# A change to a kernel

A Trainium2 kernel in raw Bass. Each change is traced through the code before it is run; then its result is given, and at the end why.

## The inputs

From the reference program:

~~~python
D_MODEL = 2048
BATCH = 1
SEQ = 256
DEPTH = 1
MEM_LEN = 256
HEAD_DIM = 128
DIFF_HEADS = 8
DIFF_HALF = HEAD_DIM // 2
DIFF_WIDTH = DIFF_HEADS * HEAD_DIM
MOBA_HEADS = 8
MOBA_WIDTH = MOBA_HEADS * HEAD_DIM
D_MIX = DIFF_WIDTH + MOBA_WIDTH
IN_COLS = 3 * DIFF_WIDTH + 3 * MOBA_WIDTH + D_MIX
MOBA_BLOCK = 256
MOBA_TOPK = 3
MOBA_Q_CHUNK = 32
DENSE_Q_BLOCK = 128
MEM_HEADS = 4
MEM_WIDTH = MEM_HEADS * HEAD_DIM
EPS = 1e-6
SPLITS = [DIFF_WIDTH, 2 * DIFF_WIDTH, 3 * DIFF_WIDTH,
          3 * DIFF_WIDTH + MOBA_WIDTH, 3 * DIFF_WIDTH + 2 * MOBA_WIDTH,
          3 * DIFF_WIDTH + 3 * MOBA_WIDTH]
kernel_name = "hybrid_diffattn_moba_gated_memxattn"
_drawn_inputs = setup_inputs
def setup_inputs(seed: int = 0) -> dict:
    key = jax.random.key(seed)
    ks = jax.random.split(key, 16)
    f32 = jnp.float32
    def w(k, shape, fan_in):
        return jax.random.normal(k, shape, f32) * fan_in ** -0.5
    def gain(k, shape):
        return 1.0 + 0.02 * jax.random.normal(k, shape, f32)
    return {
        "x": jax.random.normal(ks[0], (BATCH, SEQ, D_MODEL), f32),
        "mem": jax.random.normal(ks[1], (BATCH, MEM_LEN, D_MODEL), f32),
        "norm_mix_g": gain(ks[2], (DEPTH, D_MODEL)),
        "w_in": w(ks[3], (DEPTH, D_MODEL, IN_COLS), D_MODEL),
        "lambda_q1": 0.1 * jax.random.normal(ks[4], (DEPTH, DIFF_HALF), f32),
        "lambda_k1": 0.1 * jax.random.normal(ks[5], (DEPTH, DIFF_HALF), f32),
        "lambda_q2": 0.1 * jax.random.normal(ks[6], (DEPTH, DIFF_HALF), f32),
        "lambda_k2": 0.1 * jax.random.normal(ks[7], (DEPTH, DIFF_HALF), f32),
        "subln_g": gain(ks[8], (DEPTH, HEAD_DIM)),
        "w_out": w(ks[9], (DEPTH, D_MIX, D_MODEL), D_MIX),
        "norm_mem_g": gain(ks[10], (DEPTH, D_MODEL)),
        "mem_norm_g": gain(ks[11], (DEPTH, D_MODEL)),
        "w_q_mem": w(ks[12], (DEPTH, D_MODEL, MEM_WIDTH), D_MODEL),
        "w_kv_mem": w(ks[13], (DEPTH, D_MODEL, 2 * MEM_WIDTH), D_MODEL),
        "w_o_mem": w(ks[14], (DEPTH, MEM_WIDTH, D_MODEL), MEM_WIDTH),
        "final_g": gain(ks[15], (D_MODEL,)),
    }
def setup_inputs(seed=0):
    import zlib
    import numpy as np
    out = dict(_drawn_inputs(seed))
    spreads = {}
    factors = {'norm_mix_g': 4.109,
     'lambda_k1': 5.593,
     'lambda_q2': 5.852,
     'subln_g': 8.0,
     'norm_mem_g': 8.0,
     'mem_norm_g': 8.0,
     'final_g': 2.744}
    for name, (base, spread) in spreads.items():
        noise = np.random.default_rng([zlib.crc32(name.encode()), seed]).standard_normal(out[name].shape)
        drawn = base * np.exp(spread * noise) if base else spread * noise
        out[name] = __import__('jax').numpy.asarray(drawn.astype(out[name].dtype))
    for name, factor in factors.items():
        out[name] = (out[name] * factor).astype(out[name].dtype)
    return out
~~~

## The kernel

This version passes the check below. Parts that the changes do not touch are left out, as marked.

~~~python
from contextlib import ExitStack
import concourse.bass as bass
from concourse import mybir
F32 = mybir.dt.float32
F32R = mybir.dt.float32r
I32 = mybir.dt.int32
ACT = mybir.ActivationFunctionType
ALU = mybir.AluOpType
AX = mybir.AxisListType
P = 128
SEQ = 256
DM = 2048
NT = SEQ // P
KO = DM // P
COLS = 512
GK = 4
NG = KO // GK
HEADS = 8
PAIRS = 2 * HEADS // 2
KIND_PAIRS = HEADS // 2
HALF_D = P // 2
PAIR_HALVES = 4 * NG
SPLITS = 4
RAW = 8
EPS = 1e-6
LAM_INIT = 0.2
MASKED = -3.0e38
DIFF_SCALE = float(HALF_D) ** -0.5
HEAD_SCALE = float(P) ** -0.5
RSQRT_SEED = float(0x5F3759DF)
RSQRT_STEPS = 10
class Kind:
    def __init__(self, name, maps, scale, first_pair):
        self.name, self.maps, self.scale, self.first_pair = name, maps, scale, first_pair
        self.diff = maps == 2
DIFF = Kind("diff", 2, DIFF_SCALE, 0)
MOBA = Kind("moba", 1, HEAD_SCALE, KIND_PAIRS)
TAIL = ([("out", 0, g) for g in range(3)] + [("out", 1, g) for g in range(3)]
# ... lines 39 to 42 left out
WO_HALF0 = 2 * len(TAIL)
TAIL_GROUP0 = PAIRS * 2 * NG
TAIL_HALF0 = 2 * TAIL_GROUP0
STREAM = [(what, n, g, hf) for what, n, g in TAIL for hf in range(2)] + [
    ("wo", n, 0, hf) for n in range(4) for hf in range(2)]
BLOCKS = ([("x", 0, 4), ("x", 1, 6), ("x", 2, 4), ("x", 3, 6)]
          + [("mem", 0, 4), ("mem", 1, 6), ("x1", 0, 4), ("mem", 2, 6), ("mem", 3, 4),
             ("x1", 1, 4), ("x1", 2, 4), ("x1", 3, 4)])
BLOCK_AFTER = {5: 4, 6: 5, 8: 6, 9: 7, 10: 8, 11: 9, 14: 10, 19: 11}
WO_PIECES = (((0, 512, 2), (512, 512, 3), (1024, 512, 4), (1536, 512, 5)),
             ((0, 512, 0), (512, 512, 1), (1024, 512, 6), (1536, 256, 7), (1792, 256, 2)))
X_PARTS = ((0, 256), (256, 512), (512, 1024), (1024, 1536), (1536, 2048))
WARM_UP = (5, 4, 2)
def done_at(what, n, g):
    return TAIL_HALF0 + 2 * (TAIL.index((what, n, g)) + 1)
def wait(engine, semaphore, value):
    if isinstance(value, int) and value <= 0:
        return
    engine.wait_ge(semaphore, value)
def program(nc, x, mem, norm_mix_g, w_in, lambda_q1, lambda_k1, lambda_q2, lambda_k2,
            subln_g, w_out, norm_mem_g, mem_norm_g, w_q_mem, w_kv_mem, w_o_mem, final_g, out):
    with ExitStack() as ctx:
        def sbuf(name, shape, dtype=F32):
            return ctx.enter_context(nc.sbuf_tensor(name, shape, dtype))
        def sem(name):
            return ctx.enter_context(nc.semaphore(name))
# ... lines 69 to 78 left out
        mems = sbuf("mems", [P, NT, DM])
# ... lines 80 to 83 left out
        probT = sbuf("probT", [P, 2, 3, P])
# ... lines 85 to 87 left out
        ident = sbuf("ident", [P, P])
# ... lines 89 to 96 left out
        final_gs = w_raw[:, 0:2].rearrange("p h k n -> p (h k n)")
        def carve(tensor, start, *shape):
            size = 1
            for s in shape:
                size *= s
            flat = tensor[:, start:start + size]
            if len(shape) == 1:
                return flat, start + size
            names = "abcd"[:len(shape)]
            view = flat.rearrange(f"p ({' '.join(names)}) -> p {' '.join(names)}",
                                  **{n: s for n, s in zip(names, shape)})
            return view, start + size
        qk_sum, at = carve(pool, 0, 4, SEQ)
        gate_sb, at = carve(pool, at, NT, 2 * P)
        sig_sb, at = carve(pool, at, NT, 2 * P)
        prob_sb, at = carve(pool, at, 2, 2, SEQ + P)
        y_sb, at = carve(pool, at, NT, 2 * P)
        junk, at = carve(pool, at, COLS)
        assert at <= 9 * COLS
        r_rows = y_sb[:, :, 0:P]
        junk_row, _ = carve(pool, 0, DM)
        lam_in, _ = carve(pool, DM, 4, HALF_D)
        lam_prod, _ = carve(pool, DM + 4 * HALF_D, 2, HALF_D)
        qm_sb, at = carve(pool, 0, NT, COLS)
        km_sb, at = carve(pool, at, NT, COLS)
        vm_sb = km_sb
        qmT_sb, at = carve(pool, at, 4, SEQ)
        kmT_sb, at = carve(pool, at, 4, SEQ)
        assert at <= 8 * COLS
        mem_flat = mems[:, :, :].rearrange("p t d -> p (t d)")
        pm_sb, at = carve(mem_flat, 0, NT, 4, SEQ)
        pmT_sb, at = carve(mem_flat, at, NT, 2, 4, P)
        result = mems
        def columns(start, *shape):
            return carve(small, start, *shape)
        x_sq, at = columns(0, NT)
        x_ms, at = columns(at, NT)
        r_x, at = columns(at, NT)
        neg_r_x, at = columns(at, NT)
        r_q = {}
        for kind in (DIFF, MOBA):
            r_q[kind.name], at = columns(at, NT)
        newton, at = columns(at, 4)
        neg_max, at = columns(at, 2, 2, 2)
        exp_sum, at = columns(at, 2, 2, 2)
        inv_sum1, at = columns(at, 2, 2)
        mix, at = columns(at, 2, 2)
        inv_sum0, at = columns(at, 2, 2)
        inv_sq, at = columns(at, 2, 2)
        o_sq, at = columns(at, 2, 2)
        o_ms, at = columns(at, 2, 2)
        r_o, at = columns(at, 2, 2)
        y_scale, at = columns(at, 2, 2)
        lam_dot, at = columns(at, 2)
        lam_exp, at = columns(at, 2)
        neg_lam, at = columns(at, 1)
        mem_sq4, at = columns(at, NT, 4)
        mem_sq, at = columns(at, NT)
        sub_gain, at = columns(at, 1)
        warm, at = columns(at, 1)
        x1_tot, at = columns(at, NT)
        x2_tot, at = columns(at, NT)
        mem_ms, at = columns(at, NT)
        r_mem, at = columns(at, NT)
        x1_sq, at = columns(at, NT, 4)
        x1_ms, at = columns(at, NT)
        r_x1, at = columns(at, NT)
        q_scale, at = columns(at, NT)
        neg_max_m, at = columns(at, NT, 4)
        sum_m, at = columns(at, NT, 4)
        inv_sum_m, at = columns(at, NT, 4)
        x2_sq, at = columns(at, NT, 5)
        x2_base, at = columns(at, NT)
        x2_ms, at = columns(at, NT)
        x2_half, at = columns(at, NT)
        r_x2, at = columns(at, NT)
        assert at <= 160
        ps = ctx.enter_context(nc.psum_tensor("ps", [P, 8, COLS], F32))
        x_loaded = [sem(f"x_loaded{n}") for n in range(len(X_PARTS))]
        mem_loaded = sem("mem_loaded")
# ... lines 177 to 213 left out
        silu_steps = sem("silu_steps")
        qkT_hi_ready = sem("qkT_hi_ready")
        qkT_ready = sem("qkT_ready")
        scores_made = sem("scores_made")
        logits_ready = sem("logits_ready")
        max_ready = sem("max_ready")
        exp_ready = sem("exp_ready")
        mix_steps = sem("mix_steps")
        attn_ready = sem("attn_ready")
        probT_made = sem("probT_made")
        probT_ready = sem("probT_ready")
        pv_made = sem("pv_made")
        o_summed = sem("o_summed")
        y_steps = {"diff": sem("y_steps_diff"), "moba": sem("y_steps_moba")}
        y_ready = sem("y_ready")
        yT_made = sem("yT_made")
        yT_hi_ready = sem("yT_hi_ready")
        yT_ready = sem("yT_ready")
        mem_summed = sem("mem_summed")
# ... lines 233 to 269 left out
        x_tiles = x[0].rearrange("(t p) d -> p t d", p=P)
        mem_tiles = mem[0].rearrange("(t p) d -> p t d", p=P)
        out_tiles = out[0].rearrange("(t p) d -> p t d", p=P)
        block = ctx.enter_context(nc.Block())
        @block.sync
        def _(sp):
            SLABS = {("diff", 0): (0, 1), ("diff", 1): (2, 6), ("moba", 0): (3, 4), ("moba", 1): (5, 7)}
            def load_pair_half(kind, pair, local, n):
                wait(sp, lo_made, PAIR_HALVES * pair + n - RAW + 1)
                for part, slab in enumerate(SLABS[kind.name, n // (2 * NG)]):
                    sp.dma_start(w_raw[:, n % RAW, :, part * 2 * P:(part + 1) * 2 * P],
                                 in_slabs[n % (2 * NG)][:, :, slab, bass.ds(2 * P * local, 2 * P)]
                                 ).then_inc(half_loaded[n % RAW], 16)
            def load_x(n):
                a, b = X_PARTS[n]
                sp.dma_start(xs[:, :, a:b], x_tiles[:, :, a:b]).then_inc(x_loaded[n], 16)
            load_x(0)
            for n in range(PAIR_HALVES):
                load_pair_half(DIFF, 0, 0, n)
                if n in (0, 1, 3, 5):
                    load_x((n + 1) // 2 + 1)
                if n == 5:
                    for row, vec in ((0, norm_mem_g), (KO, mem_norm_g)):
                        sp.dma_start(gains[row:row + KO, :], vec[0].rearrange("(k p) -> k p", p=P)
                                     ).then_inc(gains_loaded, 16)
                    sp.dma_start(gains[2 * KO:2 * KO + 1, :], subln_g).then_inc(gains_loaded, 16)
                if n == 6:
                    for i, vec in enumerate((lambda_q1, lambda_k1, lambda_q2, lambda_k2)):
                        sp.dma_start(lam_in[:, i], vec[0].partition_broadcast(P)).then_inc(lam_loaded, 16)
            with sp.Fori(1, KIND_PAIRS) as j:
                for n in range(PAIR_HALVES):
                    load_pair_half(DIFF, j, j, n)
            with sp.Fori(KIND_PAIRS, PAIRS) as j:
                for n in range(PAIR_HALVES):
                    load_pair_half(MOBA, j, j - KIND_PAIRS, n)
            sp.dma_start(mems[:, :, :], mem_tiles).then_inc(mem_loaded, 16)
            for i, (what, n, g, hf) in enumerate(STREAM):
                first_col = n * COLS + (COLS if what == "vm" else 0)
                sp.wait_ge(lo_made, TAIL_HALF0 + i - RAW + 1)
                for k in range(GK // 2):
                    sp.dma_start(w_raw[:, i % RAW, k], tail_groups[what][2 * g + hf][:, k, first_col:first_col + COLS]
                                 ).then_inc(half_loaded[i % RAW], 16)
            sp.wait_ge(lo_made, TAIL_HALF0 + WO_HALF0 + 2)
            sp.dma_start(final_gs, final_g.partition_broadcast(P)).then_inc(final_g_loaded, 16)
            sp.wait_ge(out_ready[0], 1)
            sp.dma_start(out_tiles[:, 0, :], result[:, 0, :]).then_inc(out_stored, 16)
            for i, (q, engine) in enumerate(((0, 0), (2, 1), (1, 0), (3, 1))):
                sp.wait_ge(out_ready[engine], (2, 1, 3, 2)[i])
                cols = slice(q * COLS, (q + 1) * COLS)
                sp.dma_start(out_tiles[:, 1, cols], result[:, 1, cols]).then_inc(out_stored, 16)
            sp.wait_ge(out_stored, 16 * 5)
        CONSTS = 2 + 2 * HEADS
        @block.gpsimd
        def _(pool_e):
            pool_e.memset(ident[:, :], 0.0).then_inc(ident_ready, 1)
            pool_e.memset(warm, 0.0).then_inc(warm_ready, 1)
            pool_e.iota(dist[:, :], pattern=[[1, SEQ]], base=-P, channel_multiplier=-1,
                        allow_small_or_imprecise_dtypes=True).then_inc(consts_ready, 1)
            pool_e.wait_ge(ident_ready, 1)
            pool_e.affine_select(out=ident[:, :], in_=ident[:, :], compare_op=ALU.not_equal, fill=1.0,
                                 base=0, pattern=[[-1, P]], channel_multiplier=1).then_inc(ident_ready, 1)
            pool_e.wait_ge(consts_ready, 1)
            pool_e.affine_select(out=dist[:, :], in_=dist[:, :], compare_op=ALU.is_ge, fill=MASKED,
                                 base=P, pattern=[[-1, SEQ]], channel_multiplier=1).then_inc(consts_ready, 1)
            for h in range(HEADS):
                for kind in range(2):
                    pool_e.memset(slopes[:, kind * HEADS + h:kind * HEADS + h + 1],
                                  2.0 ** (-8.0 * (h + 1) / HEADS)).then_inc(consts_ready, 1)
            def alibi_pair(j):
                wait(pool_e, max_ready, 2 * j)
                for u in range(2):
                    slope = slopes[:, bass.ds(2 * j + u, 1)].to_broadcast([P, SEQ])
                    pool_e.tensor_tensor(alibi[:, u], dist[:, :], slope, ALU.mult).then_inc(alibi_ready, 1)
            pool_e.wait_ge(consts_ready, CONSTS)
            alibi_pair(0)
            with pool_e.Fori(1, PAIRS) as j:
                alibi_pair(j)
        @block.tensor
        def _(pe):
            def half_group(half, slot, banks, hi, lo, k0, first, last):
                first_half = isinstance(half, int) and half == 0
                if first_half:
                    pe.wait_ge(first_lo, 1)
                else:
                    wait(pe, lo_made, half + 1)
                for k in range(GK // 2):
                    if first_half and k == 1:
                        pe.wait_ge(lo_made, 1)
                    for t in range(NT):
                        tok = slice(t * P, (t + 1) * P)
                        acc = ps[:, banks[t], :]
                        pe.matmul(acc, hi[:, k0 + k, tok], w_hi[:, slot, k], start=first and k == 0, stop=False)
                        pe.matmul(acc, hi[:, k0 + k, tok], w_lo[:, slot, k], start=False, stop=False)
                        m = pe.matmul(acc, lo[:, k0 + k, tok], w_hi[:, slot, k], start=False,
                                      stop=last and k == GK // 2 - 1)
                m.then_inc(half_done, 1)
            def keep_busy(count):
                with pe.Fori(0, count):
                    pe.matmul(ps[:, 2, 0:P], ident[:, :], ident[:, :], start=True, stop=True)
            def transpose_block(b):
                source, n, bank = BLOCKS[b]
                rows_of = {"x": xs, "mem": mems, "x1": xs}[source]
                before = [c for c in range(b) if BLOCKS[c][2] == bank]
                if source == "x" and n > 0:
                    pe.wait_ge(x_loaded[n + 1], 16)
                if source == "mem":
                    pe.wait_ge(mem_loaded, 16)
                if source == "x1":
                    pe.wait_ge(x1_ready, NT * (n + 1))
                if before:
                    pe.wait_ge(block_lo, 2 * (before[-1] + 1))
                for i in range(2):
                    if source == "x" and n == 0:
                        pe.wait_ge(x_loaded[i], 16)
                    for k in range(2):
                        for t in range(NT):
                            col = n * COLS + (2 * i + k) * P
                            m = pe.transpose(ps[:, bank + i, (k * NT + t) * P:(k * NT + t + 1) * P],
                                             rows_of[:, t, col:col + P], ident[:, :])
                    m.then_inc(block_made, 1)
                    if source == "x" and n == 0:
                        keep_busy(WARM_UP[1 + i])
            def project_qk(half, slot, k0, first, last):
# ... lines 393 to 397 left out
                for k in range(GK // 2):
# ... lines 399 to 408 left out
                    for c in range(4):
                        m = pe.matmul(ps[:, c, 0:SEQ], w_lo[:, slot, k, c * P:(c + 1) * P], aT_hi[:, k0 + k, :],
                                      start=False, stop=last and k == GK // 2 - 1)
                m.then_inc(half_done, 1)
            def attend_scores(n, a, kind):
                if n == 10:
                    pe.wait_ge(qkT_ready, 2 * a + 2)
                    for u in range(2):
                        parts = [slice(c * HALF_D, (c + 1) * HALF_D) if kind.diff else slice(0, P)
                                 for c in range(kind.maps)]
                        for lhs, rhs, first, last in ((qT_hi, 0, True, False), (qT_hi, 1, False, False),
                                                      (qT_lo, 0, False, True)):
                            for c, part in enumerate(parts):
                                pe.matmul(ps[:, 2 * u + c, 0:SEQ], lhs[part, u, P:SEQ], kT_parts[part, u, rhs],
                                          start=first, stop=last)
                        for c, part in enumerate(parts):
                            pe.matmul(ps[:, 2 * u + c, SEQ:2 * SEQ], qT_hi[part, u, 0:P],
                                      kT_parts[part, u, :, 0:P], start=True, stop=False)
                        for c, part in enumerate(parts):
                            m = pe.matmul(ps[:, 2 * u + c, SEQ + P:2 * SEQ], qT_lo[part, u, 0:P],
                                          kT_parts[part, u, 0, 0:P], start=False, stop=True)
                        m.then_inc(scores_made, 1)
                if n == 15:
                    wait(pe, yT_ready, a)
                    for u in range(2):
                        pe.wait_ge(attn_ready if kind.diff else exp_ready, 2 * a + u + 1)
                        for i, col in enumerate((SEQ, 0, P)):
                            m = pe.transpose(ps[:, 6 + u, i * P:(i + 1) * P], prob_sb[:, u, 0, col:col + P],
                                             ident[:, :])
                        m.then_inc(probT_made, 1)
            def attend_values(n, a):
                if n == 2:
                    pe.wait_ge(v_ready, 2 * a + 2)
                    for u in range(2):
                        pe.wait_ge(probT_ready, 2 * a + u + 1)
                        head = slice(u * P, (u + 1) * P)
                        for t, i, kt in ((0, 0, 0), (1, 1, 0), (1, 2, 1)):
                            m = pe.matmul(ps[:, 6 + u, t * P:(t + 1) * P], probT[:, u, i], v_sb[:, kt, head],
                                          start=kt == 0, stop=kt == t)
                        m.then_inc(pv_made, 1)
                if n == 7:
                    pe.wait_ge(y_ready, a + 1)
                    for u in range(2):
                        for t in range(NT):
                            m = pe.transpose(ps[:, 6, (u * NT + t) * P:(u * NT + t + 1) * P],
                                             y_sb[:, t, u * P:(u + 1) * P], ident[:, :])
                    m.then_inc(yT_made, 1)
            def pair_window(j, kind, first=False):
                for n in range(PAIR_HALVES):
                    within = n % (2 * NG)
# ... lines 459 to 464 left out
                    if n < PAIR_HALVES // 2:
                        if first:
                            pe.wait_ge(block_lo, n + 1)
                        project_qk(PAIR_HALVES * j + n, n % SPLITS, within * (GK // 2), within == 0,
                                   within == 2 * NG - 1)
                    else:
                        half_group(PAIR_HALVES * j + n, n % SPLITS, (4, 5), aT_hi, aT_lo, within * (GK // 2),
                                   within == 0, within == 2 * NG - 1)
# ... lines 473 to 489 left out
            pe.wait_ge(mix_gain_loaded, 16)
            pe.transpose(ps[:, 3, 0:KO], mix_gain[:, :], ident[0:KO, 0:KO]).then_inc(gainsT_made, 1)
            transpose_block(0)
            pair_window(0, DIFF, True)
# ... lines 494 to 501 left out
            for w, (what, n, g) in enumerate(TAIL):
                if (what, n, g) == ("out", 0, 0):
                    pe.wait_ge(max_ready, 2 * PAIRS)
                if (what, n, g) == ("out", 2, 0):
                    pe.wait_ge(x1_ready, NT * 1)
                if (what, n, g) == ("out", 3, 0):
                    pe.wait_ge(x1_ready, NT * 2)
                if what == "km" and g == 0:
                    pe.wait_ge(x1_ready, NT * 3)
                if what == "vm" and g == 0:
                    pe.wait_ge(x1_ready, NT * 4)
                if what == "qm":
                    b = BLOCKS.index(("x1", g, 4))
                    pe.wait_ge(block_lo, 2 * (max(b, BLOCKS.index(("mem", 2, 6))) + 1))
                hi, lo = operand[what]
                for hf in range(2):
                    if (what, n, g, hf) == ("out", 0, 3, 1):
                        pe.wait_ge(yT_ready, PAIRS)
                    k0 = (g * GK if what in ("out", "km", "vm") else 0) + hf * (GK // 2)
                    half_group(TAIL_HALF0 + 2 * w + hf, (2 * w + hf) % SPLITS, banks_of[what, n], hi, lo, k0,
                               g == 0 and hf == 0, g == NG - 1 and hf == 1)
                    if 2 * w + hf <= 7:
                        attend_values(2 * w + hf, PAIRS - 1)
                if w in BLOCK_AFTER:
                    transpose_block(BLOCK_AFTER[w])
                if (what, n, g) == ("km", 0, 2):
                    pe.wait_ge(qm_ready, NT)
                    for h in range(4):
                        for t in range(NT):
                            m = pe.transpose(ps[:, 4 + h // 2, ((h % 2) * NT + t) * P:((h % 2) * NT + t + 1) * P],
                                             qm_sb[:, t, h * P:(h + 1) * P], ident[:, :])
                        if h % 2:
                            m.then_inc(qmT_made, 1)
                if (what, n, g) == ("vm", 0, 0):
                    pe.wait_ge(km_ready, NT)
                    for h in range(4):
                        for t in range(NT):
                            m = pe.transpose(ps[:, 6 + h // 2, ((h % 2) * NT + t) * P:((h % 2) * NT + t + 1) * P],
                                             km_sb[:, t, h * P:(h + 1) * P], ident[:, :])
                        if h % 2:
                            m.then_inc(kmT_made, 1)
# ... lines 543 to 558 left out
            def memory_output(t):
                pe.wait_ge(pmT_ready[0], t + 1)
                pe.wait_ge(pmT_ready[1], t + 1)
                for h in range(4):
                    head = slice(h * P, (h + 1) * P)
                    for kb in range(2):
                        m = pe.matmul(ps[:, t, head], vm_sb[:, kb, head], pmT_sb[:, t, kb, h],
                                      start=kb == 0, stop=kb == 1)
                m.then_inc(omT_made, 1)
# ... lines 568 to 576 left out
                def split_rows(h):
                    half = 2 * (col // COLS) + h // 2
                    cols = slice(col % COLS, col % COLS + width)
                    if half < SPLITS:
                        return wo_hi[:, half, h % 2, cols], wo_lo[:, half, h % 2, cols]
                    return w_hi[:, half % SPLITS, h % 2, cols], w_lo[:, half % SPLITS, h % 2, cols]
# ... lines 583 to 601 left out
        def _(act):
            def split_hi(half, i, turn, tail=False):
                act.wait_ge(half_loaded[i % RAW], 32 * (turn + i // RAW + 1))
                raw = w_raw[:, i % RAW]
                if tail and i in range(WO_HALF0, WO_HALF0 + SPLITS):
                    act.activation(wo_hi[:, i - WO_HALF0], raw, ACT.Copy).then_inc(hi_made, 1)
                    return
                behind = 2 * SPLITS if tail and i >= WO_HALF0 else SPLITS
                wait(act, half_done, half - behind + 1)
                if isinstance(half, int) and half == 0:
                    act.activation(w_hi[:, 0, 0], raw[:, 0], ACT.Copy).then_inc(first_hi, 1)
                    act.activation(w_hi[:, 0, 1], raw[:, 1], ACT.Copy).then_inc(hi_made, 1)
                    return
                act.activation(w_hi[:, i % SPLITS], raw, ACT.Copy).then_inc(hi_made, 1)
            def block_hi_bank(b, i):
                source, n, bank = BLOCKS[b]
                first_gain = {"x": 0, "x1": KO, "mem": 2 * KO}[source]
                act.wait_ge(block_made, 2 * b + i + 1)
                for k in (2 * i, 2 * i + 1):
                    into = cT_hi[:, k] if source == "x1" else aT_hi[:, GK * n + k]
                    gain = first_gain + GK * n + k
                    m = act.activation(into, ps[:, bank + i, (k % 2) * SEQ:(k % 2 + 1) * SEQ], ACT.Identity,
                                       scale=gainsT[:, gain:gain + 1])
                m.then_inc(block_hi, 1)
            def chunk_b_out(a, t):
                gate = ps[:, 4 + t, 2 * P:4 * P]
                act.activation(sig_sb[:, t], gate, ACT.Exp, scale=neg_r_x[:, t:t + 1])
                act.activation(gate_sb[:, t], gate, ACT.Identity, scale=r_x[:, t:t + 1]).then_inc(gate_ready, 1)
                act.activation(v_sb[:, t], ps[:, 4 + t, 0:2 * P], ACT.Identity, scale=r_x[:, t:t + 1]
                               ).then_inc(v_ready, 1)
            def attend_scores(n, a, kind):
                if n == 8:
                    act.wait_ge(half_done, PAIR_HALVES * a + PAIR_HALVES // 2)
                    wait(act, qkT_ready, 2 * a)
                    act.activation(qk_sum, ps[:, 0:4, SEQ:2 * SEQ], ACT.Copy).then_inc(qk_side_ready, 1)
                if n == 9:
                    act.wait_ge(q_summed, a + 1)
                    act.activation(qT_hi[:, :, :], qk_sum[:, 0:2], ACT.Copy).then_inc(qkT_hi_ready, 1)
                    act.wait_ge(k_summed, a + 1)
                    act.activation(kT_parts[:, :, 0, :], qk_sum[:, 2:4], ACT.Copy).then_inc(qkT_hi_ready, 1)
                if n in (12, 13):
                    u = n - 12
                    act.wait_ge(max_ready, 2 * a + u + 1)
                    for c in range(kind.maps):
                        for t in (1, 0):
                            cols = slice(0, SEQ) if t == 1 else slice(SEQ, SEQ + P)
                            m = act.activation(prob_sb[:, u, c, cols], prob_sb[:, u, c, cols], ACT.Exp,
                                               bias=neg_max[:, u, t, c:c + 1],
                                               accum_out=exp_sum[:, c, u, t:t + 1])
                    m.then_inc(exp_ready, 1)
            def attend_values(n, a, kind):
                if n == 0:
                    act.wait_ge(half_done, PAIR_HALVES * (a + 1))
                    chunk_b_out(a, 0)
                    for u in range(2):
                        act.wait_ge(probT_made, 2 * a + u + 1)
                        act.activation(probT[:, u].rearrange("p i q -> p (i q)"), ps[:, 6 + u, 0:3 * P], ACT.Copy
                                       ).then_inc(probT_ready, 1)
                if n == 1:
                    chunk_b_out(a, 1)
                if n == 4 and kind.diff:
                    for u in range(2):
                        act.wait_ge(pv_made, 2 * a + u + 1)
                        for t in range(NT):
                            m = act.activation(junk[:, (2 * u + t) * P:(2 * u + t + 1) * P],
                                               ps[:, 6 + u, t * P:(t + 1) * P],
                                               ACT.Square, accum_out=o_sq[:, u, t:t + 1])
                        m.then_inc(o_summed, 1)
                if n == 10:
                    gain = sub_gain[:, 0:1] if kind.diff else 1.0
                    act.wait_ge(yT_made, a + 1)
                    act.activation(yT_hi[:, bass.ds(2 * a, 2), :], ps[:, 6, :].rearrange("p (u s) -> p u s", s=SEQ),
                                   ACT.Identity, scale=gain).then_inc(yT_hi_ready, 1)
            def pair_window(j, before, kind):
                for n in range(PAIR_HALVES):
                    split_hi(PAIR_HALVES * j + n + 2, n + 2, 2 * j)
                    attend_values(n, j - 1, before)
                    attend_scores(n, j, kind)
            act.dma_start(mix_gain[:, :], norm_mix_g[0].rearrange("(k p) -> k p", p=P)).then_inc(mix_gain_loaded, 16)
# ... lines 681 to 706 left out
            act.wait_ge(r_x_ready, 1)
            with act.Fori(1, KIND_PAIRS) as j:
                pair_window(j, DIFF, DIFF)
            pair_window(KIND_PAIRS, DIFF, MOBA)
            with act.Fori(KIND_PAIRS + 1, PAIRS) as j:
                pair_window(j, MOBA, MOBA)
            block_half = {2 * w + 2: b for w, b in BLOCK_AFTER.items()}
            for i in range(2 * len(TAIL)):
                split_hi(TAIL_HALF0 + i + 2, i + 2, 2 * PAIRS, True)
                if i <= 11:
                    attend_values(i, PAIRS - 1, MOBA)
                if i in block_half:
                    block_hi_bank(block_half[i], 0)
                if i - 1 in block_half:
                    block_hi_bank(block_half[i - 1], 1)
                if i in (17, 19, 27, 39):
                    n = {17: 0, 19: 1, 27: 2, 39: 3}[i]
                    act.wait_ge(x1_ready, NT * (n + 1))
                    for t in range(NT):
# ... lines 726 to 729 left out
                if i in range(28, 36):
                    t, q = (i - 28) // 4, i % 4
                    if i == 28:
                        act.wait_ge(mem_loaded, 16)
                    act.activation(junk[:, :], mems[:, t, q * COLS:(q + 1) * COLS], ACT.Square,
                                   accum_out=mem_sq4[:, t, q:q + 1]).then_inc(mem_summed, 1)
                    act.wait_ge(mem_summed, i - 27)
# ... lines 737 to 794 left out
        def _(dve):
            def split_lo(half, i, tail=False):
                over_yT = tail and i in range(WO_HALF0, WO_HALF0 + SPLITS)
                hi = wo_hi[:, i - WO_HALF0] if over_yT else w_hi[:, i % SPLITS]
                lo = wo_lo[:, i - WO_HALF0] if over_yT else w_lo[:, i % SPLITS]
                if isinstance(half, int) and half == 0:
                    dve.wait_ge(first_hi, 1)
                    dve.tensor_tensor(lo[:, 0], w_raw[:, 0, 0], hi[:, 0].bitcast(F32), ALU.subtract
                                      ).then_inc(first_lo, 1)
                    dve.wait_ge(hi_made, 1)
                    dve.tensor_tensor(lo[:, 1], w_raw[:, 0, 1], hi[:, 1].bitcast(F32), ALU.subtract
                                      ).then_inc(lo_made, 1)
                    return
                dve.wait_ge(hi_made, half + 1)
                dve.tensor_tensor(lo, w_raw[:, i % RAW], hi.bitcast(F32), ALU.subtract).then_inc(lo_made, 1)
            def block_lo_bank(b, i):
                source, n, bank = BLOCKS[b]
                first_gain = {"x": 0, "x1": KO, "mem": 2 * KO}[source]
                dve.wait_ge(block_hi, 2 * b + i + 1)
                for k in (2 * i, 2 * i + 1):
                    hi, lo = (cT_hi[:, k], cT_lo[:, k]) if source == "x1" else \
                             (aT_hi[:, GK * n + k], aT_lo[:, GK * n + k])
                    gain = first_gain + GK * n + k
                    m = dve.scalar_tensor_tensor(lo, ps[:, bank + i, (k % 2) * SEQ:(k % 2 + 1) * SEQ],
                                                 gainsT[:, gain:gain + 1], hi.bitcast(F32),
                                                 ALU.mult, ALU.subtract)
                m.then_inc(block_lo, 1)
            def rsqrt(y, a, scratch, steps, done):
                dve.tensor_scalar(y.bitcast(I32), a.bitcast(I32), -0.5, RSQRT_SEED, ALU.mult, ALU.add
                                  ).then_inc(steps, 1)
                for i in range(3):
                    dve.wait_ge(steps, done + 3 * i + 1)
                    dve.scalar_tensor_tensor(scratch, a, -0.5, y, ALU.mult, ALU.mult).then_inc(steps, 1)
                    dve.wait_ge(steps, done + 3 * i + 2)
                    dve.tensor_tensor(scratch, scratch, y, ALU.mult).then_inc(steps, 1)
                    dve.wait_ge(steps, done + 3 * i + 3)
                    dve.scalar_tensor_tensor(y, scratch, 1.5, y, ALU.add, ALU.mult).then_inc(steps, 1)
                dve.wait_ge(steps, done + RSQRT_STEPS)
            def silu_piece(a, i):
                t, half = i // 2, slice((i % 2) * P, (i % 2 + 1) * P)
                dve.wait_ge(gate_ready, 2 * a + t + 1)
                s, gate = sig_sb[:, t, half], gate_sb[:, t, half]
                dve.tensor_scalar(s, s, 1.0, None, ALU.add).then_inc(silu_steps, 1)
                dve.wait_ge(silu_steps, 12 * a + 3 * i + 1)
                dve.reciprocal(s, s).then_inc(silu_steps, 1)
                dve.wait_ge(silu_steps, 12 * a + 3 * i + 2)
                dve.tensor_tensor(gate, gate, s, ALU.mult).then_inc(silu_steps, 1)
            def attend_scores(n, a, kind):
# ... lines 843 to 857 left out
                if n in (11, 12):
# ... lines 859 to 871 left out
                    for i, (t, cols) in enumerate(((1, slice(0, SEQ)), (0, slice(SEQ, SEQ + P)))):
                        dve.wait_ge(logits_ready, 6 * a + 3 * u + i + 2)
                        m = dve.tensor_reduce(neg_max[:, u, t, 0:kind.maps], prob_sb[:, u, 0:kind.maps, cols],
                                              axis=AX.X, op=ALU.max, negate=True)
                    m.then_inc(max_ready, 1)
                if n in (13, 14) and kind.diff:
                    u = n - 13
                    dve.wait_ge(exp_ready, 2 * a + u + 1)
                    dve.reciprocal(inv_sum1[:, u], exp_sum[:, 1, u]).then_inc(mix_steps, 1)
                    dve.wait_ge(mix_steps, 4 * local + 2 * u + 1)
# ... lines 882 to 884 left out
                    for t, cols in ((1, slice(0, SEQ)), (0, slice(SEQ, SEQ + P))):
                        m = dve.scalar_tensor_tensor(prob_sb[:, u, 0, cols], prob_sb[:, u, 1, cols],
                                                     mix[:, u, t:t + 1], prob_sb[:, u, 0, cols],
                                                     ALU.mult, ALU.add)
                    m.then_inc(attn_ready, 1)
            def attend_values(n, a, kind):
                local = a - kind.first_pair
                if n in (1, 2, 3, 4):
                    silu_piece(a, n - 1)
                if n == 5:
                    steps = y_steps[kind.name]
                    if kind.diff:
                        done = local * (5 + RSQRT_STEPS)
                        dve.wait_ge(o_summed, 2 * local + 2)
                        dve.reciprocal(inv_sum0, exp_sum[:, 0]).then_inc(steps, 1)
                        dve.wait_ge(steps, done + 1)
                        dve.tensor_tensor(inv_sq, inv_sum0, inv_sum0, ALU.mult).then_inc(steps, 1)
                        dve.wait_ge(steps, done + 2)
                        dve.scalar_tensor_tensor(o_ms, o_sq, 1.0 / P, inv_sq, ALU.mult, ALU.mult
                                                 ).then_inc(steps, 1)
                        dve.wait_ge(steps, done + 3)
                        dve.tensor_scalar(o_ms, o_ms, EPS, None, ALU.add).then_inc(steps, 1)
                        dve.wait_ge(steps, done + 4)
                        flat = "p u t -> p (u t)"
                        rsqrt(r_o.rearrange(flat), o_ms.rearrange(flat), newton, steps, done + 4)
                        dve.tensor_tensor(y_scale, r_o, inv_sum0, ALU.mult).then_inc(steps, 1)
                        dve.wait_ge(steps, done + 5 + RSQRT_STEPS)
                    else:
                        dve.reciprocal(y_scale, exp_sum[:, 0]).then_inc(steps, 1)
                        dve.wait_ge(steps, local + 1)
                if n == 6:
                    dve.wait_ge(pv_made, 2 * a + 2)
                    dve.wait_ge(silu_steps, 12 * a + 12)
                    for u in range(2):
                        for t in range(NT):
                            head = slice(u * P, (u + 1) * P)
                            m = dve.scalar_tensor_tensor(y_sb[:, t, head], ps[:, 6 + u, t * P:(t + 1) * P],
                                                         y_scale[:, u, t:t + 1], gate_sb[:, t, head],
                                                         ALU.mult, ALU.mult)
                    m.then_inc(y_ready, 1)
                if n == 10:
                    gain = sub_gain[:, 0:1] if kind.diff else 1.0
                    hi = yT_hi[:, bass.ds(2 * a, 2), :]
                    lo = yT_lo[:, bass.ds(2 * a, 2), :]
                    dve.wait_ge(yT_hi_ready, a + 1)
                    dve.scalar_tensor_tensor(lo, ps[:, 6, :].rearrange("p (u s) -> p u s", s=SEQ), gain,
                                             hi.bitcast(F32), ALU.mult, ALU.subtract).then_inc(yT_ready, 1)
            def pair_window(j, before, kind):
                for n in range(PAIR_HALVES):
                    split_lo(PAIR_HALVES * j + n + 2, n + 2)
                    attend_values(n, j - 1, before)
                    attend_scores(n, j, kind)
            def row_rms(sums, ms, r, steps, extra):
                dve.tensor_scalar(ms, sums, 1.0 / DM, EPS, ALU.mult, ALU.add).then_inc(steps, 1)
                dve.wait_ge(steps, extra + 1)
                rsqrt(r, ms, newton[:, 0:NT], steps, extra + 1)
# ... lines 941 to 988 left out
                attend_scores(n, 0, DIFF)
            with dve.Fori(1, KIND_PAIRS) as j:
                pair_window(j, DIFF, DIFF)
            pair_window(KIND_PAIRS, DIFF, MOBA)
            with dve.Fori(KIND_PAIRS + 1, PAIRS) as j:
                pair_window(j, MOBA, MOBA)
            block_half = {2 * w + 2: b for w, b in BLOCK_AFTER.items()}
            for i in range(2 * len(TAIL)):
                split_lo(TAIL_HALF0 + i + 2, i + 2, True)
                if i <= 10:
                    attend_values(i, PAIRS - 1, MOBA)
                if i in block_half:
                    block_lo_bank(block_half[i], 0)
                if i - 1 in block_half:
                    block_lo_bank(block_half[i - 1], 1)
                if i in (14, 16, 26, 38):
                    n = {14: 0, 16: 1, 26: 2, 38: 3}[i]
                    dve.wait_ge(half_done, done_at("out", n, 3))
                    for t in range(NT):
# ... lines 1008 to 1069 left out
            for t in range(NT):
# ... lines 1071 to 1097 left out
                for i in range(3):
# ... lines 1099 to 1101 left out
                    dve.scalar_tensor_tensor(y, s, 1.5, y, ALU.add, ALU.mult
                                             ).then_inc(r_x2_steps if i < 2 else r_x2_ready, 1)
                dve.wait_ge(r_x2_ready, t + 1)
                dve.wait_ge(x2_gained, pieces)
# ... lines 1106 to 1108 left out
_INS = ["x", "mem", "norm_mix_g", "w_in", "lambda_q1", "lambda_k1", "lambda_q2", "lambda_k2",
        "subln_g", "w_out", "norm_mem_g", "mem_norm_g", "w_q_mem", "w_kv_mem", "w_o_mem", "final_g"]
def kernel(**inputs):
# ... lines 1112 to 1116 left out
    for name in _INS:
        a = np.ascontiguousarray(inputs[name])
        arrays[f"in_{name}"] = a
        args.append(nc.dram_tensor(f"in_{name}", a.shape, mybir.dt.from_np(a.dtype), kind="ExternalInput").ap())
    out = nc.dram_tensor("out", (1, SEQ, DM), F32, kind="ExternalOutput").ap()
# ... lines 1122 to 1125 left out
~~~

## The check

Each version is built for the chip and then run in the instruction-level simulator with its race detector on. The run must end, and the outputs must be finite and agree with the reference within bounds. A version can fail by a data race, a semaphore race, a deadlock, NaN or inf, wrong values, a read of memory that it has not written, or a refusal by the build. The simulator fills memory that was never written with NaN and refuses most reads of bytes that still belong to an earlier tile.

## Change 1, to the kernel above

~~~diff
--- before.py
+++ after.py
@@ -4,6 +4,7 @@
 F32 = mybir.dt.float32
 F32R = mybir.dt.float32r
 I32 = mybir.dt.int32
+U16 = mybir.dt.uint16
 ACT = mybir.ActivationFunctionType
 ALU = mybir.AluOpType
 AX = mybir.AxisListType
@@ -53,6 +54,8 @@
              ((0, 512, 0), (512, 512, 1), (1024, 512, 6), (1536, 256, 7), (1792, 256, 2)))
 X_PARTS = ((0, 256), (256, 512), (512, 1024), (1024, 1536), (1536, 2048))
 WARM_UP = (5, 4, 2)
+TURN_AT = (9, 10)
+MEM_LOAD_AT = 13
 def done_at(what, n, g):
     return TAIL_HALF0 + 2 * (TAIL.index((what, n, g)) + 1)
 def wait(engine, semaphore, value):
@@ -127,6 +130,10 @@
         pm_sb, at = carve(mem_flat, 0, NT, 4, SEQ)
         pmT_sb, at = carve(mem_flat, at, NT, 2, 4, P)
         result = mems
+        prob_planes, at = carve(mem_flat, 0, 2, SEQ + P)
+        prob_planes = prob_planes.bitcast(U16)
+        probT_planes, at = carve(mem_flat, at, 2, SEQ + P)
+        probT_planes = probT_planes.bitcast(U16)
         def columns(start, *shape):
             return carve(small, start, *shape)
         x_sq, at = columns(0, NT)
@@ -220,7 +227,8 @@
         exp_ready = sem("exp_ready")
         mix_steps = sem("mix_steps")
         attn_ready = sem("attn_ready")
-        probT_made = sem("probT_made")
+        planes_ready = sem("planes_ready")
+        planes_turned = [sem("planes_turned0"), sem("planes_turned1")]
         probT_ready = sem("probT_ready")
         pv_made = sem("pv_made")
         o_summed = sem("o_summed")
@@ -283,6 +291,11 @@
             def load_x(n):
                 a, b = X_PARTS[n]
                 sp.dma_start(xs[:, :, a:b], x_tiles[:, :, a:b]).then_inc(x_loaded[n], 16)
+            def turn_probabilities(a, u):
+                sp.wait_ge(planes_ready, 2 * a + u + 1)
+                sp.nop(nofuse=True)
+                sp.dma_start_transpose(probT_planes[:, u].rearrange("p (i q) -> p i q", q=P), prob_planes[:, u]
+                                       ).then_inc(planes_turned[u], 16)
             load_x(0)
             for n in range(PAIR_HALVES):
                 load_pair_half(DIFF, 0, 0, n)
@@ -299,16 +312,24 @@
             with sp.Fori(1, KIND_PAIRS) as j:
                 for n in range(PAIR_HALVES):
                     load_pair_half(DIFF, j, j, n)
+                    if n in TURN_AT:
+                        turn_probabilities(j - 1, n - TURN_AT[0])
             with sp.Fori(KIND_PAIRS, PAIRS) as j:
                 for n in range(PAIR_HALVES):
                     load_pair_half(MOBA, j, j - KIND_PAIRS, n)
-            sp.dma_start(mems[:, :, :], mem_tiles).then_inc(mem_loaded, 16)
+                    if n in TURN_AT:
+                        turn_probabilities(j - 1, n - TURN_AT[0])
             for i, (what, n, g, hf) in enumerate(STREAM):
                 first_col = n * COLS + (COLS if what == "vm" else 0)
                 sp.wait_ge(lo_made, TAIL_HALF0 + i - RAW + 1)
                 for k in range(GK // 2):
                     sp.dma_start(w_raw[:, i % RAW, k], tail_groups[what][2 * g + hf][:, k, first_col:first_col + COLS]
                                  ).then_inc(half_loaded[i % RAW], 16)
+                if i in TURN_AT:
+                    turn_probabilities(PAIRS - 1, i - TURN_AT[0])
+                if i == MEM_LOAD_AT:
+                    sp.wait_ge(probT_ready, 2 * PAIRS)
+                    sp.dma_start(mems[:, :, :], mem_tiles).then_inc(mem_loaded, 16)
             sp.wait_ge(lo_made, TAIL_HALF0 + WO_HALF0 + 2)
             sp.dma_start(final_gs, final_g.partition_broadcast(P)).then_inc(final_g_loaded, 16)
             sp.wait_ge(out_ready[0], 1)
@@ -340,10 +361,19 @@
                 for u in range(2):
                     slope = slopes[:, bass.ds(2 * j + u, 1)].to_broadcast([P, SEQ])
                     pool_e.tensor_tensor(alibi[:, u], dist[:, :], slope, ALU.mult).then_inc(alibi_ready, 1)
+            def merge_probabilities(a):
+                for u in range(2):
+                    pool_e.wait_ge(planes_turned[u], 16 * a + 16)
+                    pool_e.nop(nofuse=True)
+                    pool_e.tensor_copy(probT[:, u].rearrange("p i q -> p (i q)").bitcast(U16)
+                                       .rearrange("p (c h) -> p h c", h=2),
+                                       probT_planes[:, u].rearrange("p (h c) -> p h c", h=2)).then_inc(probT_ready, 1)
             pool_e.wait_ge(consts_ready, CONSTS)
             alibi_pair(0)
             with pool_e.Fori(1, PAIRS) as j:
                 alibi_pair(j)
+                merge_probabilities(j - 1)
+            merge_probabilities(PAIRS - 1)
         @block.tensor
         def _(pe):
             def half_group(half, slot, banks, hi, lo, k0, first, last):
@@ -428,25 +458,18 @@
                             m = pe.matmul(ps[:, 2 * u + c, SEQ + P:2 * SEQ], qT_lo[part, u, 0:P],
                                           kT_parts[part, u, 0, 0:P], start=False, stop=True)
                         m.then_inc(scores_made, 1)
-                if n == 15:
+            def attend_values(n, a):
+                if n == 4:
                     wait(pe, yT_ready, a)
-                    for u in range(2):
-                        pe.wait_ge(attn_ready if kind.diff else exp_ready, 2 * a + u + 1)
-                        for i, col in enumerate((SEQ, 0, P)):
-                            m = pe.transpose(ps[:, 6 + u, i * P:(i + 1) * P], prob_sb[:, u, 0, col:col + P],
-                                             ident[:, :])
-                        m.then_inc(probT_made, 1)
-            def attend_values(n, a):
-                if n == 2:
                     pe.wait_ge(v_ready, 2 * a + 2)
                     for u in range(2):
                         pe.wait_ge(probT_ready, 2 * a + u + 1)
                         head = slice(u * P, (u + 1) * P)
-                        for t, i, kt in ((0, 0, 0), (1, 1, 0), (1, 2, 1)):
+                        for t, i, kt in ((0, 2, 0), (1, 0, 0), (1, 1, 1)):
                             m = pe.matmul(ps[:, 6 + u, t * P:(t + 1) * P], probT[:, u, i], v_sb[:, kt, head],
                                           start=kt == 0, stop=kt == t)
                         m.then_inc(pv_made, 1)
-                if n == 7:
+                if n == 9:
                     pe.wait_ge(y_ready, a + 1)
                     for u in range(2):
                         for t in range(NT):
@@ -520,7 +543,7 @@
                     k0 = (g * GK if what in ("out", "km", "vm") else 0) + hf * (GK // 2)
                     half_group(TAIL_HALF0 + 2 * w + hf, (2 * w + hf) % SPLITS, banks_of[what, n], hi, lo, k0,
                                g == 0 and hf == 0, g == NG - 1 and hf == 1)
-                    if 2 * w + hf <= 7:
+                    if 2 * w + hf <= 9:
                         attend_values(2 * w + hf, PAIRS - 1)
                 if w in BLOCK_AFTER:
                     transpose_block(BLOCK_AFTER[w])
@@ -649,17 +672,22 @@
                                                bias=neg_max[:, u, t, c:c + 1],
                                                accum_out=exp_sum[:, c, u, t:t + 1])
                     m.then_inc(exp_ready, 1)
+                if n in (14, 15):
+                    u = n - 14
+                    if kind.diff:
+                        act.wait_ge(attn_ready, 2 * (a - kind.first_pair) + u + 1)
+                    else:
+                        act.wait_ge(exp_ready, 2 * a + u + 1)
+                    act.activation(prob_planes[:, u].rearrange("p (h c) -> p h c", h=2),
+                                   prob_sb[:, u, 0, :].bitcast(U16).rearrange("p (c h) -> p h c", h=2), ACT.Copy
+                                   ).then_inc(planes_ready, 1)
             def attend_values(n, a, kind):
                 if n == 0:
                     act.wait_ge(half_done, PAIR_HALVES * (a + 1))
                     chunk_b_out(a, 0)
-                    for u in range(2):
-                        act.wait_ge(probT_made, 2 * a + u + 1)
-                        act.activation(probT[:, u].rearrange("p i q -> p (i q)"), ps[:, 6 + u, 0:3 * P], ACT.Copy
-                                       ).then_inc(probT_ready, 1)
                 if n == 1:
                     chunk_b_out(a, 1)
-                if n == 4 and kind.diff:
+                if n == 6 and kind.diff:
                     for u in range(2):
                         act.wait_ge(pv_made, 2 * a + u + 1)
                         for t in range(NT):
@@ -667,7 +695,7 @@
                                                ps[:, 6 + u, t * P:(t + 1) * P],
                                                ACT.Square, accum_out=o_sq[:, u, t:t + 1])
                         m.then_inc(o_summed, 1)
-                if n == 10:
+                if n == 12:
                     gain = sub_gain[:, 0:1] if kind.diff else 1.0
                     act.wait_ge(yT_made, a + 1)
                     act.activation(yT_hi[:, bass.ds(2 * a, 2), :], ps[:, 6, :].rearrange("p (u s) -> p u s", s=SEQ),
@@ -713,7 +741,7 @@
             block_half = {2 * w + 2: b for w, b in BLOCK_AFTER.items()}
             for i in range(2 * len(TAIL)):
                 split_hi(TAIL_HALF0 + i + 2, i + 2, 2 * PAIRS, True)
-                if i <= 11:
+                if i <= 12:
                     attend_values(i, PAIRS - 1, MOBA)
                 if i in block_half:
                     block_hi_bank(block_half[i], 0)
@@ -891,7 +919,7 @@
                 local = a - kind.first_pair
                 if n in (1, 2, 3, 4):
                     silu_piece(a, n - 1)
-                if n == 5:
+                if n == 7:
                     steps = y_steps[kind.name]
                     if kind.diff:
                         done = local * (5 + RSQRT_STEPS)
@@ -912,7 +940,7 @@
                     else:
                         dve.reciprocal(y_scale, exp_sum[:, 0]).then_inc(steps, 1)
                         dve.wait_ge(steps, local + 1)
-                if n == 6:
+                if n == 8:
                     dve.wait_ge(pv_made, 2 * a + 2)
                     dve.wait_ge(silu_steps, 12 * a + 12)
                     for u in range(2):
@@ -922,7 +950,7 @@
                                                          y_scale[:, u, t:t + 1], gate_sb[:, t, head],
                                                          ALU.mult, ALU.mult)
                     m.then_inc(y_ready, 1)
-                if n == 10:
+                if n == 12:
                     gain = sub_gain[:, 0:1] if kind.diff else 1.0
                     hi = yT_hi[:, bass.ds(2 * a, 2), :]
                     lo = yT_lo[:, bass.ds(2 * a, 2), :]
@@ -995,7 +1023,7 @@
             block_half = {2 * w + 2: b for w, b in BLOCK_AFTER.items()}
             for i in range(2 * len(TAIL)):
                 split_lo(TAIL_HALF0 + i + 2, i + 2, True)
-                if i <= 10:
+                if i <= 12:
                     attend_values(i, PAIRS - 1, MOBA)
                 if i in block_half:
                     block_lo_bank(block_half[i], 0)
~~~

### Trace

1. Hunks in order.
 - U16, `TURN_AT=(9,10)`, `MEM_LOAD_AT=13`: constants.
 - `prob_planes`, `probT_planes`: two [P,2,384] fp32 views at words 0 and 768 of `mems`, recast to [P,2,768] uint16.
 - Semaphores: `probT_made` goes; `planes_ready` and two `planes_turned` come.
 - SP: `turn_probabilities` in both loops and the tail; the `mems` load moves to stream item 13, behind `probT_ready`.
 - GpSimd: `merge_probabilities` writes `probT` and increments `probT_ready`.
 - PE: probability transposes go; values move from n=2 to 4, yT from 7 to 9, block indices permuted.
 - ACT: planes at n=14,15; the probT copy goes; squares move 4→6, yT_hi 10→12.
 - DVE: y_scale 5→7, y 6→8, yT_lo 10→12. Tail bounds become 9 (PE) and 12 (ACT, DVE).

2. Are the values right? `prob_sb[:, u, 0, :]` is 384 fp32, or 768 uint16; "(c h) -> h c" puts low halves in elements 0..383 and high halves in 384..767. ScalarE computes in fp32, and integers up to 65535 are exact there, so Copy keeps the bits. The transpose of [128,768] into [128,6,128] gives block i, partition c, column q = source row q, column 128i+c. Blocks 0..2 are low halves and 3..5 high. The merge's "(h c)" into "(c h)" pairs block i with block i+3. Thus `probT[:,u,0]` is columns 0:128, index 1 is 128:256, and index 2 is 256:384, the t=0 strip. Old order was (SEQ,0,P); the new tuples (0,2,0),(1,0,0),(1,1,1) match it.

3. Operand legality. ScalarE and GpSimd operands are SBUF, with no PSUM on GpSimd. GpSimd's copy stays in each partition, so its unsynchronised cores do not matter. The Trainium skill's DMA page asks a transpose for HWDGE, an SBUF destination, 2-byte elements, partitions a multiple of 16 and 32-byte alignment: SP, SBUF, uint16, 128, and row offsets of 0, 1536, 3072 and 4608 bytes within `mems`. Its dtype row names bf16 and fp16; uint16 is 2-byte and the mover does no arithmetic. Builder acceptance beyond that is not shown. All transposes come from SP, so the two-stream corruption warning does not apply.

4. Who writes the planes before the first read? For a=0 ACT writes them at n=14,15 after `attn_ready` ≥1, 2, raised by DVE at n=13,14; SP waits `planes_ready` ≥1, 2; GpSimd waits `planes_turned[u]` ≥16. ACT's first window is left out, so its call for n=14,15 is not visible. For a=3, `attn_ready` is 7, 8. For a=4 and 7 (moba) ACT waits `exp_ready` ≥ 2a+u+1, raised by itself at n=12,13. Every block has a writer.

5. Can `prob_planes` be overwritten while the DMA still reads? ACT at n=14 of window a+1 first runs `split_hi(16(a+1)+16)`, which waits `half_done` ≥ 16(a+1)+13. PE's values for a sit at n=4 of that window, behind `probT_ready` ≥ 2a+2, behind both full 16 counts. PE matmuls finish in program order, so that count proves the DMA and merge are over. The same chain orders the next DMA write of `probT_planes` after the merge's read, and the next merge's write of `probT` after the matmuls.

6. Semaphore counts: `planes_turned[0]` receives 16 per pair, waits are 16, 32, ..., 128. Each u has its own semaphore and only one DMA is in flight on it, so partial counts of two DMAs cannot mix. `probT_ready` has one incrementing engine: 1..16.

7. `prob_sb` reuse: the removed PE transposes took waits with them. DVE rewrites the logits in window a+1 at n=11, partly left out; its printed `split_lo` first waits `hi_made` for half 16(a+1)+13, made by ACT at n=11, after ACT's n=15 of window a. ScalarE is strict FIFO, so the plane reads are earlier.

8. Deadlock in window j=1: PE at n=4 waits `probT_ready` ≥1, 2. SP turns u=1 after loading n=10, which needs `lo_made` ≥ 16+10-7=19, half 18, made at DVE n=0. ACT n=0 makes its hi after `half_done` ≥15. PE's n=4 is not upstream. GpSimd runs `alibi_pair(1)` before merge(0), so alibi is not stuck behind it. SP's eight-deep ring supplies halves meanwhile.

9. Later stages: ACT n=6 needs `pv_made` from PE n=4; DVE n=7 needs `o_summed`; DVE n=8 makes y; PE n=9 turns it, needing `lo_made` only through DVE n=7 for its own half. DVE n=8 needs ACT's split at n=8, which waits `half_done` ≥16j+7. ACT and DVE read yT at n=12, ACT before its exp. All waits point backwards.

10. Banks 6 and 7: PE n=4 waits `yT_ready` ≥a before overwriting bank 6; bank 7 was last read before `y_ready`, which PE passed at the previous n=9. For diff, ACT's squares precede DVE's y read through `o_summed`. No two engines meet there.

11. Other moved reads: gate, v and y are refilled by ACT n=0 only after `half_done` ≥ 16(a+1), past PE n=9; `exp_sum` is rewritten at ACT n=12 after DVE n=11. `r_rows` shares `y_sb`; its use is left out.

12. Tail. Turns at items 9,10 wait `planes_ready` ≥15, 16. Item 13 needs `lo_made` ≥ TAIL_HALF0+6 and `probT_ready` ≥16, so `mems` is loaded only after both plane buffers are dead. PE first needs `mem_loaded` after w=5, half 11; its values at half 4 precede. Does SP's item 13 need anything behind that block? `lo_made`+6 comes from DVE i=3, so no.

13. Does block 5 (banks 6,7, after half 13) meet yT at i=12? Half 13's `lo_made` comes from DVE i=11, before yT_lo, so that no longer orders it. PE's `yT_ready` ≥8 stands at ("out",0,3,1). The TAIL remainder is left out; DVE's wait on `done_at("out", 0, 3)` at i=14 and for ("out",1,3) at i=16 is consistent with index 6, where the wait falls on half 13 itself, ahead of the block. No printed line contradicts this.

14. Nothing found breaks. The riskiest access is the plane storage inside `mems`, closed by `sp.wait_ge(probT_ready, 2 * PAIRS)` and, between pairs, by `wait(act, half_done, half - behind + 1)`. The remaining doubt is the builder's view of the uint16 transpose and the unprinted tail order. The forecast is a pass.

Verdict before the run: it passes the check (chance of passing: 75 in 100).

### Result

The version passed the check. It also gave the right result on a Trainium2 chip.

## Why change 1 passed

A near version failed with a semaphore race:

~~~text
SemaphoreRace: Pool (I-832) waits for semaphore $160 planes_turned >= 16, which can be met by SP (I-246) (incremented it to 16) and also by SP (I-263) (incremented it to 32): on hardware the wait may pass after either.
~~~

From that version to this one:

~~~diff
--- before.py
+++ after.py
@@ -229,5 +229,5 @@
         attn_ready = sem("attn_ready")
         planes_ready = sem("planes_ready")
-        planes_turned = sem("planes_turned")
+        planes_turned = [sem("planes_turned0"), sem("planes_turned1")]
         probT_ready = sem("probT_ready")
         pv_made = sem("pv_made")
@@ -294,6 +294,7 @@
             def turn_probabilities(a, u):
                 sp.wait_ge(planes_ready, 2 * a + u + 1)
+                sp.nop(nofuse=True)
                 sp.dma_start_transpose(probT_planes[:, u].rearrange("p (i q) -> p i q", q=P), prob_planes[:, u]
-                                       ).then_inc(planes_turned, 16)
+                                       ).then_inc(planes_turned[u], 16)
             load_x(0)
             for n in range(PAIR_HALVES):
@@ -363,5 +364,6 @@
             def merge_probabilities(a):
                 for u in range(2):
-                    pool_e.wait_ge(planes_turned, 32 * a + 16 * (u + 1))
+                    pool_e.wait_ge(planes_turned[u], 16 * a + 16)
+                    pool_e.nop(nofuse=True)
                     pool_e.tensor_copy(probT[:, u].rearrange("p i q -> p (i q)").bitcast(U16)
                                        .rearrange("p (c h) -> p h c", h=2),
~~~

The easiest place to break is completion counting. SP issues both transposes of a pair, and `turn_probabilities` waits only on `planes_ready`, so the second can start before the first has landed. The near version gave both `.then_inc(planes_turned, 16)`, and Pool waited for 16 and then 32. Its message says a wait for `>= 16` can be met by I-246 or by I-263, likely pair 0's two transposes. Here `.then_inc(planes_turned[u], 16)` and `pool_e.wait_ge(planes_turned[u], 16 * a + 16)` give each transpose its own count.

The rule is in the message and in the Trainium skill's DMA page: engines finish independently, and two DMAs in flight on one semaphore can fill each other's count. In the near version Pool could then copy half-landed `probT_planes`; on a chip that is not run.

Across pairs one semaphore is safe. ACT's next planes at n=14 wait, through `wait(act, half_done, half - behind + 1)`, for 16(a+1)+13. PE reaches that count only past its n=4 wait on `probT_ready`, hence past Pool's wait. The two added `nop(nofuse=True)` lines change no count; what they do is not shown.

The trace in hindsight. The forecast was right. Step 6 decided it: a semaphore for each u with one DMA in flight on it, which is what the near version lacked; step 5 supplies the ordering across pairs. Step 11 is false in "gate, v and y are refilled by ACT n=0": ACT's `chunk_b_out` writes `sig_sb`, `gate_sb` and `v_sb`, while `y_sb` is written by DVE at n=8. The numbers 19 in step 8 and +6 in step 12 recount. Step 13 rested on the unprinted rest of `TAIL`, and step 4 on ACT's unprinted first window. The pass settles, for this build and run, step 3's doubt over the uint16 transpose; the chip run gave the right result too.

To carry over. When a change issues two DMAs that can be in flight together, check that each has its own semaphore if a wait counts one without the other, and that a later DMA on the same semaphore cannot start before the earlier wait has passed or the increments that it counts have arrived.
